# A change to a kernel

A Trainium2 kernel in raw Bass. Each change is traced through the code before it is run; then its result is given, and at the end why.

## The inputs

From the reference program:

~~~python
D_MODEL = 1024
BATCH = 1
SEQ = 512
DEPTH = 2
GRID_W = 64
N_MEM = 256
EPS = 1e-6
POOL_WIDTH = D_MODEL // 2
POOL_GROUPS = 4
POOL_GROUP_W = POOL_WIDTH // POOL_GROUPS
POOL_WINDOWS = (2, 4, 8, 16)
MLA_HEADS = 8
MLA_NOPE = 64
MLA_ROPE = 32
MLA_V = 64
MLA_QK = MLA_NOPE + MLA_ROPE
Q_LORA = D_MODEL // 4
KV_LORA = D_MODEL // 8
ROPE_THETA = 10000.0
Q_BLOCK = 128
W_IN_EVEN = POOL_WIDTH + Q_LORA + KV_LORA + MLA_ROPE
MIX_EVEN = POOL_WIDTH + MLA_HEADS * MLA_V
NA_HEADS = 16
NA_HEAD_DIM = 64
NA_KH = 8
NA_KW = 16
NA_WIDTH = NA_HEADS * NA_HEAD_DIM
MEM_HEADS = 4
MEM_HEAD_DIM = D_MODEL // MEM_HEADS
D_FF = 4 * D_MODEL
CTX_LEN = 256
N_RET_HEADS = 4
RET_HEAD_DIM = 128
N_GLA_HEADS = 4
GLA_KEY_DIM = 64
GLA_VAL_DIM = 128
GLA_GATE_RANK = 16
GLA_GATE_NORM = 16.0
D_FF_2 = 4 * D_MODEL
CHUNK = 64
ROPE_BASE = 10000.0
LN2 = 0.6931471805599453
RET_W = N_RET_HEADS * RET_HEAD_DIM
GLA_K = N_GLA_HEADS * GLA_KEY_DIM
GLA_V = N_GLA_HEADS * GLA_VAL_DIM
MIX_W = RET_W + GLA_V
def setup_inputs(seed=0):
    out = dict(first_inputs(seed))
    for name, value in second_inputs(seed + 1).items():
        if name != "x":
            out[name + "_2"] = value
    return out
def setup_inputs(seed=0):
    import zlib
    import numpy as np
    out = dict(_drawn_inputs(seed))
    spreads = {}
    factors = {'mix_norm_g': 4.163,
     'xattn_norm_g': 8.0,
     'mem_q_g': 8.0,
     'mem_tok_norm_g': 8.0,
     'mem_k_g': 8.0,
     'pool_scale': 4.696,
     'q_lora_g': 8.0,
     'kv_lora_g': 8.0,
     'mla_q_g': 8.0,
     'mla_k_g': 8.0,
     'na_q_g': 8.0,
     'na_k_g': 8.0,
     'na_rpb': 7.082,
     'ctx_2': 2.776,
     'norm1_g_2': 8.0,
     'gla_gate_b_2': 8.0,
     'gla_norm_g_2': 28.604,
     'norm2_g_2': 8.0,
     'final_g_2': 7.203}
    for name, (base, spread) in spreads.items():
        noise = np.random.default_rng([zlib.crc32(name.encode()), seed]).standard_normal(out[name].shape)
        drawn = base * np.exp(spread * noise) if base else spread * noise
        out[name] = jnp.asarray(drawn.astype(out[name].dtype))
    for name, factor in factors.items():
        out[name] = (out[name] * factor).astype(out[name].dtype)
    return out
~~~

## The kernel

This version passes the check below. Parts that the changes do not touch are left out, as marked.

~~~python
from contextlib import ExitStack
import concourse.bass as bass
import numpy as np
from concourse import mybir
F = mybir.dt.float32
R = mybir.dt.float32r
ALU = mybir.AluOpType
ACT = mybir.ActivationFunctionType
AX = mybir.AxisListType.X
EPS = 1e-6
S, C, D = 512, 256, 1024
NEG = -1.0e30
# ... lines 13 to 27 left out
COFF, CN = {}, 0
# ... lines 29 to 34 left out
    def then_inc(self, *label):
        g = self.eng
        g.n += 1
        if self.ins is not None:
            self.ins.then_inc(g.sem, 1)
        g.name(label, g.sem, g.n)
# ... lines 41 to 43 left out
    def then_inc(self, sem, *label):
        g = self.eng
        g.sent[id(sem)] = g.sent.get(id(sem), 0) + 16
        if self.ins is not None:
            self.ins.then_inc(sem, 16)
        g.name(label, sem, g.sent[id(sem)])
# ... lines 50 to 58 left out
    def wait_ge(self, *label):
        if label and self.e is None:
            return
        sem, value = self.counts[label] if label else (self.sem, self.n)
        if self.seen.get(id(sem), 0) < value:
            self.seen[id(sem)] = value
            if self.e is not None:
                self.e.wait_ge(sem, value)
    def matmul(self, o, l, r, start, stop):
        return Issued(self, self.e and self.e.matmul(o, l, r, start=start, stop=stop, skip_group_check=True))
    def transpose(self, o, i, ident):
        return Issued(self, self.e and self.e.transpose(o, i, ident))
    def activation(self, o, i, f, **kw):
        return Issued(self, self.e and self.e.activation(o, i, f, **kw))
# ... lines 73 to 75 left out
    def tensor_tensor(self, o, a, b, op):
        return Issued(self, self.e and self.e.tensor_tensor(o, a, b, op))
    def tensor_scalar(self, o, a, s1, s2, op0, op1=None):
        if op1 is None:
            return Issued(self, self.e and self.e.tensor_scalar(o, a, s1, None, op0))
        return Issued(self, self.e and self.e.tensor_scalar(o, a, s1, s2, op0, op1))
    def scalar_tensor_tensor(self, o, a, s1, b, op0, op1):
        return Issued(self, self.e and self.e.scalar_tensor_tensor(out=o, in0=a, scalar=s1, in1=b, op0=op0, op1=op1))
# ... lines 84 to 103 left out
        self.bank, self.ps, self.t0, self.n, self.opens = bank, ps, t0, n, opens
# ... lines 105 to 107 left out
        self.m, self.c0, self.views = m, c0, views
# ... lines 109 to 118 left out
def program(nc, A, out):
# ... lines 120 to 184 left out
    SQ = [place([128, S]) for _ in range(2)]
# ... lines 186 to 194 left out
    P = [ctx.enter_context(nc.psum_tensor(f"ps{i}", [128, 512], F)) for i in range(8)]
    def cst(name, rows_=128, cols=None):
        o = COFF[name]
        w = dict(CSTS)[name] if cols is None else cols
        return CST[0:rows_, o:o + w]
# ... lines 200 to 209 left out
    def feat(i, ms, segs, c0s=None):
# ... lines 211 to 226 left out
        u.segs = segs
# ... lines 228 to 231 left out
        u.segs, n = segs, len(segs)
# ... lines 233 to 290 left out
        segs = both if l == 0 else lat
# ... lines 292 to 322 left out
    ar = Area(D1)
# ... lines 324 to 329 left out
    ar = Area(D1S)
# ... lines 331 to 333 left out
    E0.PT, E0.V = [ar([128, 4, S]) for _ in range(2)], ar([128, 4, 512])
    E0.R, E0.U, E0.U2 = [ar([128, S + 32]) for _ in range(4)], ar([128, S + 32]), ar([128, S + 32])
    E0.PW, E0.RQ, E0.RQS, E0.NRQ = ar([128, 4, 128]), ar([128, 64]), ar([128, 64]), ar([128, 64])
    ar = Area(pt, pt + 16384)
    E0.CQ, E0.CKV, E0.KR, E0.KSQ, E0.SN = ar([128, 2, S]), ar([128, S]), ar([128, S]), ar([128, S]), ar([128, S])
    E0.WKV = ar([128, 1024])
    ar = Area(HRbase := DYN, D1S)
# ... lines 341 to 345 left out
    ar = Area(D1S)
    O1 = Tiles()
    O1.M = place([128, 2, 8, S], R, ar.at)
    O1.Q, O1.K, O1.V = ar([128, 8, S]), ar([128, 8, S]), ar([128, 4, D])
    O1.SB = [ar([128, 4, 256]) for _ in range(2)]
    O1.PT = [ar([128, 2, S]) for _ in range(2)]
    O1.BT = [ar([128, 272]) for _ in range(2)]
    O1.BE = [ar([128, 512]) for _ in range(2)]
    O1.MASK, O1.RCOL = ar([128, 512]), ar([128, 4])
    O1.EPQ, O1.EPR = (O1.SB[i][:, 0:2, :].rearrange("p a b -> p (a b)") for i in range(2))
    ar = Area(D1S)
    MA = Tiles()
    MA.Q, MA.M = place([128, 8, S], F, ar.at), ar([128, 2, 8, S], R)
    MA.SB = [ar([128, 4, 256]) for _ in range(2)]
    MA.PT = [ar([128, 2, S]) for _ in range(2)]
    def ff_area(T, with_ada):
        ar = Area(DYN + 2 * 8 * T * 4)
        f = Tiles()
        f.HID = [ar([128, 2, 4, T], R) for _ in range(2)]
        if with_ada:
            f.ADA = [ar([128, 2048]) for _ in range(2)]
            f.ACC = [ar([128, 2, 256]) for _ in range(2)]
            f.ACH = [ar([128, 2, 512], R) for _ in range(2)]
            f.ROW = [ar([1, 512]) for _ in range(2)]
# ... lines 370 to 373 left out
    ar = Area(D1)
    CIN = [place([128, D], F, D1 + 49152 + 4096 * i) for i in range(2)]
    T = S + C
    ar = Area(D1)
    H = Tiles()
    H.Q, H.K, gqk = ar([128, 4, T]), ar([128, 4, T]), ar.at
    H.GQ, H.GK, H.MG = ar([128, 2, T]), ar([128, 2, T]), place([128, 4, T], F, gqk)
    H.RG = [place([128, S], F, ar.at + 2048 * i) for i in range(3)]
    H.KT = ar([128, 6, 256])
    H.GV, H.DT, H.UP, H.DEC = ar([128, 6, 512]), ar([33, T]), ar([33, 512]), ar([128, 2, 12])
# ... lines 384 to 392 stand in the diff
    ar = Area(YB + 8192, YB + 16384)
    H.CT, H.GS = ar([128, XR]), [ar([128, 256]) for _ in range(2)]
    ar = Area(HRbase, D1)
    XN = ar([128, 8, S])
    OT = [ar([128, D]) for _ in range(4)]
    RT, MT = ST4[0], ST4[1]
    def ret_tasks(l):
        out_ = []
        for h in range(4):
            out_ += [(h, i, 0, S, i == 0, i == 5) for i in range(6)]
            if l == 0:
                out_ += [(h, i, S, C, i == 4, i == 5) for i in (4, 5)]
        return out_
    def last_task(l, h, z):
        return [y for y, t in enumerate(ret_tasks(l)) if t[0] == h and int(t[2] > 0) == z][-1]
    def head_end(l, h):
        return [y for y, t in enumerate(ret_tasks(l)) if t[0] == h][-1]
    def segs_of(l):
        return both if l == 0 else lat
    def ret_units(l):
        tasks, out_ = ret_tasks(l), []
        steps = ([("var", 0, 2), ("end", 0, 4), ("var", 1, 4), ("end", 1, 6), ("half", 0, 6), ("half", 1, 7)] if l == 0 else
                 [("var", 0, 2), ("end", 0, 4)])
        for h in range(4):
            if h > 0:
                out_.append(("factors", h))
# ... lines 419 to 424 stand in the diff
        return out_ if l == 0 else out_[:-2] + [("half", 2, 0)] + out_[-2:] + [("half", 3, 0)]
    def out_bank(l, h, z):
        return 2 + z if l == 0 else 2 + h % 2
    def ret_bank(l, u):
# ... lines 429 to 435 left out
    def gla_units(l):
        n, out_ = len(gla_work(l)), [("gate", 0, y) for y in range(10)]
        sums = [("sum", x) for x in range(len(gla_sums(l)) + 1)]
        for d in range(2):
            out_ += [("cum", d, j) for j in range(2)] + [("kv", d, c, j) for c in (0, 4, 8) for j in range(2)]
            for y in range(max(n, 10 if d == 0 else 0)):
                if y < n:
                    out_.append(("work", d, y))
                if d == 0 and y < 10:
                    out_.append(("gate", 1, y))
                if d == 1 and y >= 8:
                    out_.append(sums.pop(0))
        return out_ + sums
    def gla_banks(l):
        seq, work = [], gla_work(l)
        for u in gla_units(l):
            if u[0] == "gate" and u[2] < 6:
                seq.append(("gx", u[1], u[2]))
            elif u[0] == "gate" and u[2] < 9:
                seq += [("gend", u[1], i) for i in two(u[2] - 6)]
            elif u[0] in ("cum", "kv"):
                seq += [(*u, z) for z in range(2)]
            elif u[0] == "work":
# ... lines 459 to 463 left out
    def mixed_units(l):
        r, g, out_, y = ret_units(l), gla_units(l), [], 0
# ... lines 466 to 484 left out
    def tensor(pe):
        free = {b: [] for b in range(8)}
        def opening(b):
            for label in free[b]:
                pe.wait_ge(*label)
# ... lines 490 to 493 left out
        def feature(u, x, ready_k, pairs=None):
            wv = weights(u)
            ss = [v.s for v in u.tiles[0].views]
            for pair in u.pairs if pairs is None else pairs:
                for kk in range(u.kc):
                    for label in ready_k(kk, ss):
                        pe.wait_ge(*label)
                    for t in pair:
                        for (a, b) in TERMS:
                            first, last = kk == 0 and (a, b) == (0, 0), kk == u.kc - 1 and (a, b) == (1, 0)
# ... lines 504 to 513 left out
        def tokens(u, x, ready_k):
            wv = weights(u)
            for t in u.tiles:
                v = t.views[0]
                for kk in range(8):
                    for label in ready_k(kk, [int(t.m > 3)]):
                        pe.wait_ge(*label)
                    for (a, b) in TERMS:
                        first, last = kk == 0 and (a, b) == (0, 0), kk == 7 and (a, b) == (1, 0)
# ... lines 523 to 527 left out
        def square_sum(key, bank, n, ks, buf, count=8):
            for k in ks:
                if k == 0:
                    opening(bank)
                pe.wait_ge("square", key, k)
                pe.matmul(P[bank][:, 0:n], cst("ones"), buf[k % 2][:, 0:n], k == 0, k == count - 1).then_inc(
                    "sumsq", key, k)
            free[bank] = [("rs", key)]
        def last_sums(key, segs):
            for s, n in segs:
# ... lines 538 to 540 left out
                for k in (6, 7):
                    pe.wait_ge("square", (key, s), k)
                    pe.matmul(P[6 + s][:, 0:n], cst("ones"), (SQ, SQC)[s][k % 2][:, 0:n], False, k == 7).then_inc("sumsq", (key, s), k)
# ... lines 544 to 563 left out
        def head_sum(key, bank, ones_, n, rows_, bufs):
            opening(bank)
            for j, b in enumerate(bufs):
                pe.wait_ge("hsq", key, j)
                pe.matmul(P[bank][0:rows_, 0:n], ones_, SQ[b][0:rows_, 0:n], j == 0, j == len(bufs) - 1).then_inc(
                    "hss", key, j)
            free[bank] = [("rs", key)]
        def attention(key, nh, nk, scores, sc_ready, sbanks, tbanks, vw, vm, dst, sb, pt, prep):
# ... lines 572 to 585 left out
            for h in range(-1, nh + 1):
                for q in range(4):
                    if h + 1 < nh:
                        for label in sc_ready(h + 1):
                            pe.wait_ge(*label)
# ... lines 591 to 597 left out
                    if h > 0 and q < vm:
                        g, m = h - 1, q
                        bk = 4 + (g + m) % 2
                        r0, r1, _ = dst(g, m)
# ... lines 602 to 635 left out
        def last_down(u, x, ready_k):
# ... lines 637 to 644 left out
            token_sums(SQ[0], ("square", ("fin", 0), 6), False, False).then_inc("sumsq", ("fin", 0), 6)
            token_sums(SQ[1], ("square", ("fin", 0), 7), False, True).then_inc("sumsq", ("fin", 0), 7)
            for i in range(4):
                out_transposes(1, i, (6, 7))
        def feed_forward(ff, tiles, x, ready_k, key, segs, l=None):
# ... lines 650 to 917 left out
    def hybrid_tensor(pe, l, feature, tokens, square_sum, opening, free, normed, project_out, feed_forward):
        nkey, segs, tasks = f"n1_{l}", segs_of(l), ret_tasks(l)
        x = normed(nkey)
        def turn(m):
# ... lines 922 to 927 left out
            pe.matmul(P[bk][:, :], cst("perm2d"), src, True, True).then_inc("rot", l, m)
# ... lines 929 to 956 left out
        def key_scores(y):
            h, i, q0, n, first, last = tasks[y]
# ... lines 959 to 962 left out
            pe.matmul(P[bk][:, 0:n], H.K[:, h, 128 * i:128 * i + 128], H.Q[:, h, q0:q0 + n], True, True).then_inc("rsc", l, y)
            free[bk] = [("decayed", l, y)]
        def values(y):
            h, i, q0, n, first, last = tasks[y]
# ... lines 967 to 972 left out
            pe.wait_ge("decayed", l, y)
            pe.matmul(P[ob][:, 0:n], H.V[:, i, 128 * h:128 * h + 128], SQ[y % 2][:, 0:n], first, last).then_inc("rpv", l, y)
            if last:
                free[ob] = [("square", ("fin", l, h, int(q0 > 0)), 0)]
        def ret(u):
# ... lines 978 to 983 left out
            elif u[0] == "var":
# ... lines 985 to 987 left out
                pe.wait_ge("square", ("fin", l, h, z), 0)
                pe.matmul(P[bk][:, 0:n], cst("ones"), RS[z][:, 0:n], True, True).then_inc("sumsq", ("fin", l, h, z), 0)
# ... lines 990 to 994 left out
        work = gla_work(l)
        def gate(d, y):
# ... lines 997 to 1002 left out
            elif y < 9:
                for i in two(y - 6):
# ... lines 1005 to 1007 left out
                    pe.matmul(P[bk][:, 0:256], cst(("GT", "LT")[d]), H.G[:, i, :], True, True).then_inc("gend", l, d, i)
                    free[bk] = [("gend_out", l, d, i)]
        def cum(d, j):
            for i in range(6):
# ... lines 1012 to 1017 left out
                if i in (3, 5):
                    ins.then_inc("cum", l, d, j, i // 4)
# ... lines 1020 to 1051 left out
        def gla(u):
            if u[0] == "gate":
                gate(*u[1:])
            elif u[0] == "cum":
                cum(*u[1:])
            elif u[0] == "kv":
                kv(*u[1:])
            elif u[0] == "work":
                d, y = u[1:]
                i, par = work[y]
# ... lines 1062 to 1064 left out
                if y + 1 < len(work):
# ... lines 1066 to 1078 left out
                                    H.GS[y % 2][:, 128 * j:128 * j + 128], False, j == 1)
                ins.then_inc("gout", l, d, i, par)
                free[ob] = [("gsum", l, d, i, par)]
            elif u[0] == "sum" and u[1] < len(gla_sums(l)):
                x, (h, z) = u[1], gla_sums(l)[u[1]]
# ... lines 1084 to 1090 stand in the diff
            if u[0] == "product":
                use = U.out2r[l][u[1] // 4]
                feature(use, H.RH, lambda kk, ss: [("clo", l, kk, s) for s in ss], [use.pairs[u[1] % 4]])
        key_scores(0)
        for mixer, u in mixed_units(l):
            {"ret": ret, "gla": gla, "out": out_half}[mixer](u)
        project_out(U.out2[l], HR2[:, :, 4:8, :], lambda kk, ss: [("clo", l, 4 + kk, s) for s in ss], f"n2_{l}", segs)
        feed_forward(U.ff2[l], FF2, HR2, normed(f"n2_{l}"), "n1_1" if l == 0 else "fin", segs)
    def scalar(act):
# ... lines 1100 to 1114 left out
        def square(j, src, n, rows_, label, *after):
# ... lines 1116 to 1119 left out
            act.activation(SQ[j][0:rows_, 0:n], src, ACT.Square).then_inc(*label)
        def squares_of(key, bufs, src, n, ks, after):
            for k in ks:
                if bufs is SQ:
                    square(k % 2, src[:, k, :], n, 128, ("square", key, k), after(k))
                    sq_free[k % 2] = ("sumsq", key, k)
                else:
# ... lines 1127 to 1129 left out
                    act.activation(bufs[k % 2][:, 0:n], src[:, k, :], ACT.Square).then_inc("square", key, k)
        def square_of(key, s, src, n, k, after):
# ... lines 1132 to 1141 left out
            act.activation(o[:, 0:n], src[:, k, :], ACT.Square).then_inc("square", (key, s), k)
# ... lines 1143 to 1146 left out
        def roots(items, inv_n):
            for (key, ps, rows_, r, label) in items:
                if rs_free[r] is not None:
                    act.wait_ge(*rs_free[r])
                act.wait_ge(*label)
                act.activation(RS[r][0:rows_, 0:ps.shape[-1]], ps, ACT.Ln, bias=EP[0:rows_, 0:1], scale=inv_n).then_inc(
                    "ln", key)
            for (key, ps, rows_, r, label) in items:
                act.wait_ge("ln", key)
                o = RS[r][0:rows_, 0:ps.shape[-1]]
                act.activation(o, o, ACT.Exp, scale=-0.5).then_inc("guess", key)
# ... lines 1158 to 1163 left out
        def norm(key, streams, hr, hr_free, cols=None, only=(0, 1), middle={}):
            for s, (ps, n, t0, sh) in enumerate(streams):
# ... lines 1166 to 1168 left out
                for label in hr_free:
                    act.wait_ge(*label)
# ... lines 1171 to 1191 left out
        def scaled_root(key, ps, r, free):
# ... lines 1193 to 1196 left out
            act.activation(RS[r][:, :], RS[r][:, :], ACT.Exp, scale=-0.5).then_inc("guess", key)
            rs_free[r] = free
        def raise_tile(key, gain, k, after, cols=None):
            act.wait_ge(*after)
            if cols is None:
                act.activation(HR1[:, 0, k, :], X[:, k, :], ACT.Copy, scale=vec(gain, k)).then_inc("nhi", key, k, 0)
            else:
# ... lines 1204 to 1206 left out
                act.activation(v, X[:, k, :], ACT.Copy, scale=vec(gain, k)).then_inc("nv", key, k, 0)
                act.wait_ge("nv", key, k, 0)
                act.activation(blocked(HR1[:, 0, k, :]), cols(v), ACT.Copy).then_inc("nhi", key, k, 0)
        def attention(key, nh, nk, sbanks, tbanks, scale, biased, vm, dst, out_hr, sb, pt, prep):
# ... lines 1211 to 1220 left out
            for h in range(-1, nh + 1):
                for q in range(4):
                    if h + 1 < nh:
# ... lines 1224 to 1227 left out
                        if biased:
                            act.activation(o, o, ACT.Exp, bias=st[:, 1:2], scale=1.0, accum_out=st[:, 2:3]).then_inc(
                                "exp", key, g, q)
                        else:
# ... lines 1232 to 1234 left out
                            act.activation(o, ps, ACT.Exp, bias=st[:, 1:2], scale=scale, accum_out=st[:, 2:3]).then_inc(
# ... lines 1236 to 1259 left out
        def feed_forward(ff, tiles, nkey, key, segs, streams, l=None):
            f1, f2 = ff
            at_t, step = [0], [0]
            if l is not None:
                act.activation(tiles.ONES[:, :], cst("ones"), ACT.Copy).then_inc("ones_r", l)
# ... lines 1265 to 1272 left out
            def first_products():
                s = step[0] - 1
                if l is not None and s in mod_first:
# ... lines 1276 to 1279 left out
                    for c in range(2):
                        act.activation(tiles.ACC[b % 2][:, c, :], tiles.ADA[b % 2][:, 0:256], ACT.Copy, scale=SIL[:, 0, c:c + 1]).then_inc(
# ... lines 1282 to 1292 left out
            def up_late(j):
                for u in f1[j]:
# ... lines 1295 to 1301 left out
                    for x, t in enumerate(u.tiles):
                        act.wait_ge("ev", u.n, t.m, 0)
                        act.activation(TMP[x][:, :], TMP[x][:, :], ACT.Square).then_inc("sqr", key, j, t.m, 0)
# ... lines 1305 to 1308 left out
            def up(j):
                if l is not None:
                    return up_late(j)
                for u in f1[j]:
                    start(u)
                    for t in u.tiles:
                        for z, v in enumerate(t.views):
# ... lines 1316 to 1324 left out
                            act.activation(tb, tb, ACT.Square).then_inc("sqr", key, j, t.m, v.s)
# ... lines 1326 to 1368 left out
        act.activation(LG[:, 0:16], vec("decay", 0, 16), ACT.Exp).then_inc("lg_exp")
        act.wait_ge("lg_1m")
        act.activation(LG[:, 32:48], LG[:, 16:32], ACT.Ln).then_inc("lg_ln")
        def x_squares(*ks):
            for k in ks:
# ... lines 1374 to 1377 left out
                act.activation(o[:, :], X[:, k, :], ACT.Square).then_inc("square", ("mix0", 0), k)
# ... lines 1379 to 1409 left out
        act.activation(E0.KSQ[64:96, :], u.tiles[1].views[0].ps[96:128, :], ACT.Square).then_inc("krsq")
# ... lines 1411 to 1426 left out
        for x, (kind, n) in enumerate(latent):
# ... lines 1428 to 1430 left out
            act.activation(squares[x % 4][:, :], ps, ACT.Square).then_inc("psq", x)
# ... lines 1432 to 1435 left out
        act.activation(E0.RQ[:, :], P[6][:, 0:64], ACT.Ln, bias=EP[:, 0:1], scale=1.0 / 96).then_inc("ln", "mlar")
        act.wait_ge("ln", "mlar")
        act.activation(E0.RQ[:, :], E0.RQ[:, :], ACT.Exp, scale=-0.5).then_inc("guess", "mlar")
        sq_free[0] = sq_free[1] = ("psum", 11)
        rs_free[0] = ("kf", 7)
        for i in (0, 2):
            act.wait_ge("val", i)
            act.activation(E0.V[:, i, :], P[latent_banks[i]][:, :], ACT.Copy).then_inc("val_out", i)
# ... lines 1444 to 1449 left out
        for h in range(-1, 9):
            for q in range(4):
                g = h + 1
                if g < 8:
# ... lines 1454 to 1457 left out
                    act.activation(E0.SB[g % 2][:, q, :], P[(4 * g + q) % 3][:, :], ACT.Exp, bias=st[:, 1:2],
                                   scale=E0.RQS[:, 16 * q + g:16 * q + g + 1], accum_out=st[:, 2:3]).then_inc("sfree", "mla", g, q)
# ... lines 1460 to 1467 left out
                if q == 0 and 3 <= h < 7:
                    m = h - 3
                    act.wait_ge("pmix", m)
                    act.activation(E0.M[:, 0, m, :], P[6][:, :], ACT.Copy, scale=vec("pool_s", m)).then_inc("mixed_hi", m)
# ... lines 1472 to 1511 left out
        for b, u in enumerate(U.na_v):
# ... lines 1513 to 1516 left out
            for t in u.tiles:
                if t.m // 2 % 2:
                    act.wait_ge(*ready(u, t))
                    act.wait_ge("rcol")
                    act.activation(O1.V[:, t.m, 256 * b:256 * b + 256], t.views[0].ps, ACT.Copy,
                                   scale=O1.RCOL[:, t.m:t.m + 1]).then_inc("ev", u.n, t.m, 0)
        act.wait_ge(*whole(U.na_v[3]))
        for h in range(-1, 17):
            for q in range(4):
                if h + 1 < 16:
# ... lines 1527 to 1529 left out
                    act.activation(o, o, ACT.Exp, bias=st[:, 0:1], scale=-1.0, accum_out=st[:, 2:3]).then_inc("exp", "na", g, q)
# ... lines 1531 to 1555 left out
        act.activation(RT[:, :], P[6][:, 0:4], ACT.Ln, bias=EP[:, 0:1], scale=1.0 / D).then_inc("ln", "fin")
        act.wait_ge("ln", "fin")
        act.activation(RT[:, :], RT[:, :], ACT.Exp, scale=-0.5).then_inc("guess", "fin")
        act.wait_ge("rs", "fin")
        for i in range(4):
            act.wait_ge("outT", i, 1)
            act.activation(OT[i][:, 512:1024], P[(2, 5, 7, 0)[i]][:, :], ACT.Copy, scale=RT[:, i:i + 1]).then_inc("out_part", i, 1)
    def hybrid_scalar(act, l, start, square, sq_free, rs_free, roots, norm, project_out, feed_forward, early_root):
        nkey, segs, tasks = f"n1_{l}", segs_of(l), ret_tasks(l)
        hr_free = [whole(U.ff[1][1][7][1]) if l == 0 else whole(U.ff2[0][1][7][-1])]
        streams = [(P[6], S, 0, lambda k: MOD[l][:, k, 0:1]), (P[7], C, S, lambda k: MOD[l][:, k, 1:2])]
        norm(nkey, streams, HR2, hr_free, only=(0,), middle={3: lambda: start(U.rg[l][0]), 5: lambda: early_root(nkey, 1, C)})
# ... lines 1568 to 1594 left out
        for t in u.tiles:
            act.wait_ge(*ready(u, t))
            for z, v in enumerate(t.views):
                act.activation(H.GQ[:, t.m, v.t0:v.t0 + v.n], v.ps, ACT.Copy, scale=0.125).then_inc("ev", u.n, t.m, z)
# ... lines 1599 to 1601 left out
        for u in U.rq[l]:
            start(u)
            for t in u.tiles:
                act.wait_ge(*ready(u, t))
                for z, v in enumerate(t.views):
                    act.activation(H.Q[:, t.m, v.t0:v.t0 + v.n], v.ps, ACT.Copy, scale=128 ** -0.5).then_inc("ev", u.n, t.m, z)
        for u in U.rk[l]:
# ... lines 1609 to 1616 stand in the diff
            if b == 1:
                factors(0)
            for t in u.tiles:
                if t.m // 2 % 2:
                    v, st, ps = H.V[:, t.m, 256 * b:256 * b + 256], ST4[4 + t.m % 2], t.views[0].ps
# ... lines 1622 to 1625 left out
                    act.activation(st[:, 2:4], st[:, 0:2], ACT.Copy, scale=-1.0 / 128).then_inc()
                    act.wait_ge()
                    for h in range(2):
                        w = v[:, 128 * h:128 * h + 128]
                        act.activation(w, w, ACT.Identity, bias=st[:, 2 + h:3 + h]).then_inc("centred", l, b, t.m, h)
# ... lines 1631 to 1636 stand in the diff
                    act.wait_ge("rpv", l, last_task(l, h, z))
                    act.wait_ge(*(("fdone", l, h - 1, z) if h > 0 else ("turned", l, 7)))
                    act.activation(TMP[z][:, 0:n], P[out_bank(l, h, z)][:, 0:n], ACT.Copy).then_inc("fcopy", l, h, z)
                    act.activation(RS[z][:, 0:n], P[out_bank(l, h, z)][:, 0:n], ACT.Square).then_inc("square", ("fin", l, h, z), 0)
            elif u[0] == "var":
# ... lines 1642 to 1648 left out
                act.activation(H.SC[:, 0:n], RS[z][:, 0:n], ACT.Square, scale=1.0 / 16).then_inc("guess2", ("fin", l, h, z))
            elif u[0] == "half":
# ... lines 1651 to 1657 left out
        gb, work, sums = gla_banks(l), gla_work(l), gla_sums(l)
        def first_outputs(y):
            i, par = work[y]
            ov = H.O[:, :, 128 * i:128 * i + 128].rearrange("p (x q) k -> p x q k", q=2)[:, :, par, :]
            act.wait_ge("gout", l, 0, i, par)
# ... lines 1663 to 1672 stand in the diff
                act.wait_ge("gx", l, d, i)
                if i >= 2:
                    act.wait_ge("g", l, d, i - 2)
                elif d == 1:
                    act.wait_ge("ke", l, 0, 4 + i)
                act.activation(x, P[gb["gx", d, i]][:, 0:256], ACT.Abs).then_inc("g_abs", l, d, i)
                act.wait_ge("g_abs", l, d, i)
                act.activation(x, x, ACT.Exp, scale=-1.0).then_inc("g_exp", l, d, i)
                act.wait_ge("g_exp", l, d, i)
                act.activation(x, x, ACT.Ln, bias=1.0).then_inc("g_ln", l, d, i)
            elif u[0] == "gate" and u[2] < 9:
                d = u[1]
                for i in two(u[2] - 6):
                    act.wait_ge("gend", l, d, i)
                    act.wait_ge(*(("ke", l, d, i - 2) if i >= 2 else ("g", l, d, 4 + i)))
                    act.activation(H.GT[i % 2][:, 0:256], P[gb["gend", d, i]][:, 0:256], ACT.Exp, scale=1.0 / 16).then_inc(
                        "gend_out", l, d, i)
            elif u[0] == "cum":
                d, j = u[1:]
                act.wait_ge(*whole(U.rv[l][1]))
                for z, (t0, n) in enumerate(both):
                    act.wait_ge("cum", l, d, j, z)
                    if d == 1:
                        act.wait_ge("gout", l, 0, *work[-1])
                    act.activation(H.QD[:, j, t0:t0 + n], P[gb["cum", d, j, z]][:, 0:n], ACT.Exp, scale=1.0 / 16).then_inc(
                        "qd_exp", l, d, j, z)
                    act.activation(H.KI[:, j, t0:t0 + n], P[gb["cum", d, j, z]][:, 0:n], ACT.Exp, scale=-1.0 / 16).then_inc(
                        "ki_exp", l, d, j, z)
            elif u[0] == "sum":
                x = u[1]
                if x < len(sums):
# ... lines 1704 to 1714 stand in the diff
                    g = H.RG[y % 3][:, 0:n]
                    act.wait_ge(*(("gnormed", l, y - 3) if y >= 3 else ("ke", l, 1, 5)))
                    act.wait_ge("sumsq", ("gla", l), y)
                    act.activation(g, P[gb["sum", y]][:, 0:n], ACT.Ln, bias=EP[:, 0:1], scale=1.0 / 128).then_inc("ln", ("gla", l, y))
# ... lines 1719 to 1725 stand in the diff
            h, z = sums[x]
            t0, n = segs[z]
            act.wait_ge("gnormed", l, x)
            act.activation(HR2[:, 0, 4 + h, t0:t0 + n], H.MG[:, h, t0:t0 + n], ACT.Copy, scale=-1.0).then_inc("chi", l, 4 + h, z)
        for mixer, u in mixed_units(l):
            {"ret": ret, "gla": gla, "out": out_half}[mixer](u)
# ... lines 1732 to 1736 left out
        norm(f"n2_{l}", [(P[6 + s], n, (0, S)[s], lambda k, s=s: MOD[l][:, 24 + k, s:s + 1]) for s, (_, n) in enumerate(streams)],
             HR2, [whole(U.out2[l][-1])], middle={3: lambda: start(U.ff2[l][0][0][0])} | (
                 {5: lambda: early_root(f"n2_{l}", 1, C)} if l == 0 else {}))
        feed_forward(U.ff2[l], FF2, f"n2_{l}", "n1_1" if l == 0 else "fin", [n for _, n in segs], streams)
    RANGES = ((640, 1152), (256, 640), (1152, 1408), (0, 256))
# ... lines 1742 to 1747 left out
    def vector(dve):
# ... lines 1749 to 1782 left out
        def norm(key, streams, hr, lo_free=(), cols=None, only=(0, 1), between=None, middle={}):
# ... lines 1784 to 1795 left out
            for x, (k, s) in enumerate(seq):
                ps, n, t0, src, g, sh = streams[s]
                if k == 0:
# ... lines 1799 to 1803 left out
                    for label in lo_free if x == 0 else ():
                        dve.wait_ge(*label)
# ... lines 1806 to 1835 left out
        def attention(key, nh, nk, sbanks, scale, bias, vm, dst, out_hr, sb, prep, biased_by=None):
# ... lines 1837 to 1845 left out
            for h in range(-1, nh + 1):
                if h + 1 == nh:
                    divide(nh - 1, 3)
                for q in range(4):
                    if h + 1 < nh:
# ... lines 1851 to 1854 left out
                        if bias:
# ... lines 1856 to 1859 left out
                            dve.scalar_tensor_tensor(o.rearrange("p (a b) -> p a b", b=64), ps.rearrange("p (a b) -> p a b", b=64),
                                                     scale, biased_by(g, q), ALU.mult, ALU.add).then_inc("sfree", key, g, q)
# ... lines 1862 to 1866 left out
                        dve.tensor_scalar(st[:, 1:2], st[:, 0:1], -1.0 if bias else -scale, None, ALU.mult).then_inc(
# ... lines 1868 to 1878 left out
        def add_to(u, streams, after=None, gain=None, tiles=None):
# ... lines 1880 to 1899 left out
        def feed_forward(ff, tiles, key, streams, l=None, gain=None):
# ... lines 1901 to 1925 left out
            def up(j):
                for u in f1[j]:
                    start(u)
                    first = l is not None and u is f1[0][0]
# ... lines 1930 to 2075 left out
        for i in (1, 3):
            dve.wait_ge("val", i)
            dve.tensor_copy(E0.V[:, i, :], P[latent_banks[i]][:, :]).then_inc("val_out", i)
# ... lines 2079 to 2231 left out
    def hybrid_vector(dve, l, start, newton, norm, add_to, project_out, feed_forward):
        nkey, segs, tasks = f"n1_{l}", segs_of(l), ret_tasks(l)
# ... lines 2234 to 2248 left out
        def turned(m):
# ... lines 2250 to 2252 left out
            dve.tensor_tensor(v, P[6 + m % 2][:, :], H.CT[:, S:2 * S], ALU.mult).then_inc("rotv", l, m)
            dve.tensor_tensor(x, x, H.CT[:, 0:S], ALU.mult).then_inc()
# ... lines 2255 to 2278 left out
        for b, u in enumerate(U.rq[l] + U.rk[l]):
# ... lines 2280 to 2283 left out
                    dve.wait_ge(*ready(u, t))
                    for z, v in enumerate(t.views):
                        dve.tensor_copy(H.K[:, t.m, v.t0:v.t0 + v.n], v.ps).then_inc("ev", u.n, t.m, z)
            if b > 0:
# ... lines 2288 to 2300 stand in the diff
                turned(6)
                turned(7)
                dve.wait_ge("x_away", l)
            start(u)
            if b == 1:
                dve.wait_ge("ret_distance", l)
                factors(0)
            for t in u.tiles:
                if t.m // 2 % 2 == 0:
                    v, st = H.V[:, t.m, 256 * b:256 * b + 256].rearrange("p (h x) -> p h x", h=2), ST4[t.m % 2]
# ... lines 2311 to 2315 left out
                    dve.wait_ge()
                    mean = st[:, 2:4].rearrange("p (h a) -> p h a", a=1).broadcast_to([128, 2, 128])
                    dve.tensor_tensor(v, ps, mean, ALU.subtract).then_inc("ev", u.n, t.m, 0)
        def part(h, c0, n):
            for y, (a, b) in enumerate(RANGES):
# ... lines 2321 to 2335 stand in the diff
                    dve.tensor_tensor(a[:, 0:n], H.CT[:, x1:x1 + n], H.CT[:, x2:x2 + n], ALU.add).then_inc()
                    dve.wait_ge()
                    dve.wait_ge("rsc", l, y)
                    dve.tensor_tensor(a[:, 0:n], ps[:, 0:n], a[:, 0:n], ALU.mult).then_inc("decayed", l, y)
                else:
                    x0 = XOFF + q0 - 128 * i
                    part(h, x0, n)
                    dve.wait_ge("rsc", l, y)
                    dve.tensor_tensor(a[:, 0:n], ps[:, 0:n], H.CT[:, x0:x0 + n], ALU.mult).then_inc("decayed", l, y)
            elif u[0] == "end":
# ... lines 2346 to 2349 left out
                dve.wait_ge("guess2", ("fin", l, h, z))
# ... lines 2351 to 2357 left out
            elif u[0] == "half":
# ... lines 2359 to 2371 left out
        gb, work, sums = gla_banks(l), gla_work(l), gla_sums(l)
# ... lines 2373 to 2376 left out
        def gate(d, y):
            if 0 < y < 7:
                i = y - 1
                dve.wait_ge("g_ln", l, d, i)
                if d == 1:
                    dve.wait_ge("cum", l, 0, 1, 1)
                    dve.wait_ge("gend", l, 0, 5)
                dve.scalar_tensor_tensor(H.G[:, i, :], P[gb["gx", d, i]][:, 0:256], 0.0, H.GT[i % 2][:, 0:256], ALU.min,
                                         ALU.subtract).then_inc("g", l, d, i)
            if y >= 7:
                for i in two(y - 7):
# ... lines 2388 to 2390 left out
                    dve.tensor_tensor(H.KE[:, i, :], H.GT[i % 2][:, 0:256], H.KT[:, i, :], ALU.mult).then_inc("ke", l, d, i)
# ... lines 2392 to 2403 left out
        def states(d, n, j):
            order = chunk_order(d)
            if d == 1 and n == 0:
                dve.wait_ge("gout", l, 0, *work[-1])
# ... lines 2408 to 2417 left out
        def clip(d, y):
            i, par = work[y]
            a = H.GS[y % 2][:, :]
            if y >= 2:
                dve.wait_ge("gout", l, d, *work[y - 2])
            elif d == 1:
                dve.wait_ge("gout", l, 0, *work[y - 2])
# ... lines 2425 to 2431 left out
        def gather(d, y):
            i, par = work[y]
            ov = H.O[:, :, 128 * i:128 * i + 128].rearrange("p (x q) k -> p x q k", q=2)[:, :, par, :]
# ... lines 2435 to 2438 left out
            gv = H.MG[:, :, 128 * i:128 * i + 128].rearrange("p (x q) k -> p x q k", q=2)[:, :, par, :]
# ... lines 2440 to 2442 left out
        def gla(u):
            if u[0] == "gate":
                gate(*u[1:])
            elif u[0] == "cum" and u[2] == 1:
                decays(u[1], 0)
            elif u[0] == "kv":
# ... lines 2449 to 2453 left out
            elif u[0] == "work":
# ... lines 2455 to 2458 left out
                if y + 1 < len(work):
                    clip(d, y + 1)
                if y > 0 and d == 1:
                    gather(d, y - 1)
                if y + 1 == len(work) and d == 1:
                    gather(d, y)
            elif u[0] == "sum" and u[1] >= 1:
                x = u[1] - 1
# ... lines 2467 to 2473 stand in the diff
                dve.wait_ge()
                dve.scalar_tensor_tensor(v, s, -1.5, v, ALU.add, ALU.mult).then_inc("gnormed", l, x)
                if x > 0:
                    gla_low(x - 1)
        def gla_low(x):
# ... lines 2479 to 2481 left out
            dve.scalar_tensor_tensor(HR2[:, 1, 4 + h, t0:t0 + n], H.MG[:, h, t0:t0 + n], -1.0,
                                     HR2[:, 0, 4 + h, t0:t0 + n].bitcast(F), ALU.mult, ALU.subtract).then_inc("clo", l, 4 + h, z)
        for mixer, u in mixed_units(l):
            {"ret": ret, "gla": gla, "out": out_half}[mixer](u)
# ... lines 2486 to 2491 left out
    def gpsimd(pl):
        def add_squares(key, segs):
            for k, s in [(k, s) for k in (1, 2, 3) for s in range(len(segs))] + [(k, s) for s in range(len(segs)) for k in (4, 5)]:
                n = segs[s]
                if k == 1:
                    pl.wait_ge("square", (key, s), 0)
                else:
                    pl.wait_ge("added", (key, s), k - 1)
                pl.wait_ge("square", (key, s), k)
                pl.tensor_tensor(RS[s][:, 0:n], RS[s][:, 0:n], (SQ, SQC)[s][k % 2][:, 0:n], ALU.add).then_inc(
                    "added", (key, s), k)
        for k in range(1, 6):
            if k == 1:
                pl.wait_ge("square", ("mix0", 0), 0)
            else:
                pl.wait_ge("added", ("mix0", 0), k - 1)
            pl.wait_ge("square", ("mix0", 0), k)
# ... lines 2509 to 2567 left out
        for l in range(2):
# ... lines 2569 to 2582 left out
            for mixer, u in mixed_units(l):
                if mixer == "ret" and u[0] == "task" and u[1] in [head_end(l, h) for h in range(4)]:
                    h = ret_tasks(l)[u[1]][0]
                    pl.wait_ge("gates_away", l, 0)
                    pl.wait_ge("rsc", l, u[1])
                    pl.dma_start(H.K[:, h, 0:nt], away[:, 0, h, 0:nt]).then_inc(s_gback[l][h], "gate_back", l, h)
                    if h == 3:
                        pl.wait_ge("rpv", l, u[1])
# ... lines 2591 to 2599 left out
                if mixer == "gla" and u == ("work", 1, 0):
# ... lines 2601 to 2604 left out
                    pl.dma_start(H.MG[:, :, 0:nt], away[:, 1, :, 0:nt]).then_inc(s_mback[l], "gate_back", l, 4)
            if l == 0:
                pl.wait_ge("decay_log", l, 3, 3)
# ... lines 2608 to 2611 left out
    def sync(sp):
# ... lines 2613 to 2618 left out
        def row_in(l, key):
# ... lines 2620 to 2622 left out
            sp.dma_start(SQ[1][0:24, :], A["mod_rows"][l]).then_inc(s_mod, "mod_in", l)
# ... lines 2624 to 2637 left out
        sp.dma_start(CST[:, :], A["cst"]).then_inc(s_first)
# ... lines 2639 to 2692 left out
        for l in range(2):
# ... lines 2694 to 2696 left out
            sp.dma_start(H.CT[:, 0:S], A["cos2d"]).then_inc(s_ret[l])
            sp.dma_start(H.CT[:, S:2 * S], A["sin2d"]).then_inc(s_ret[l], "ret_rope", l)
# ... lines 2699 to 2701 left out
            sp.dma_start(H.DR[:, :], A["drel"]).then_inc(s_drel[l], "ret_distance", l)
# ... lines 2703 to 2711 left out
    with nc.Block() as blk:
        @blk.sync
        def _(e):
            sync(Engine(e, s_sp, counts))
        @blk.tensor
        def _(e):
            tensor(Engine(e, s_pe, counts))
        @blk.scalar
        def _(e):
            scalar(Engine(e, s_act, counts))
        @blk.vector
        def _(e):
            vector(Engine(e, s_dve, counts))
        @blk.gpsimd
        def _(e):
# ... lines 2727 to 2773 left out
    ar = (row[None, :] * fr[:, None]).astype(f4).astype(np.float64)
# ... lines 2775 to 2841 left out
~~~

## The check

Each version is built for the chip and then run in the instruction-level simulator with its race detector on. The run must end, and the outputs must be finite and agree with the reference within bounds. A version can fail by a data race, a semaphore race, a deadlock, NaN or inf, wrong values, a read of memory that it has not written, or a refusal by the build. The simulator fills memory that was never written with NaN and refuses most reads of bytes that still belong to an earlier tile.

## Change 1, to the kernel above

~~~diff
--- before.py
+++ after.py
@@ -384,9 +384,8 @@
     ar = Area(HRbase, D1)
     H.G, H.QD, H.KI = ar([128, 6, 256]), ar([128, 2, T]), ar([128, 2, T])
     H.KE, H.STT, H.O = ar([128, 6, 256]), ar([128, 2, 12, 128]), ar([128, 4, T])
-    H.GSQ = [H.G[:, 2 * i:2 * i + 2, :].rearrange("p a b -> p (a b)") for i in range(2)]
     ar = Area(XB, YB)
-    H.V, H.GT = ar([128, 6, 512]), [ar([128, S]) for _ in range(2)]
+    H.V, H.GT, H.CN = ar([128, 6, 512]), [ar([128, 256]) for _ in range(2)], ar([128, 512])
     ar = Area(YB, YB + 8192)
     H.DR, H.SC = ar([128, XR]), ar([128, S])
     H.RH = place([128, 2, 4, T], R, D1)
@@ -419,6 +418,8 @@
             for x, y in enumerate(y for y, t in enumerate(tasks) if t[0] == h):
                 out_.append(("task", y))
                 out_ += [(s, h - 1, z) for s, z, w in steps if h > 0 and w == x]
+                if h < 3 and x == 3:
+                    out_.append(("ahead", h + 1))
                 if l == 1 and h > 1 and x == 1:
                     out_.append(("half", h - 2, 0))
         out_ += [("task", len(tasks))] + [(s, 3, z) for s, z, _ in steps]
@@ -1084,7 +1085,7 @@
                 bk = gb[u]
                 opening(bk)
                 pe.wait_ge("square", ("gla", l), x)
-                pe.matmul(P[bk][:, 0:segs[z][1]], cst("ones"), H.GSQ[x % 2][:, 0:segs[z][1]], True, True).then_inc(
+                pe.matmul(P[bk][:, 0:segs[z][1]], cst("ones"), SQ[x % 2][:, 0:segs[z][1]], True, True).then_inc(
                     "sumsq", ("gla", l), x)
                 free[bk] = [("mean", ("gla", l, x))]
         def out_half(u):
@@ -1609,8 +1610,12 @@
             start(u)
         def factors(h):
             for y, (c0, c1) in enumerate(RANGES):
-                act.wait_ge("decay_log", l, h, y)
-                act.activation(H.CT[:, c0:c1], H.CT[:, c0:c1], ACT.Exp).then_inc("decay", l, h, y)
+                if y == 0 and h > 0:
+                    act.wait_ge("decayed", l, head_end(l, h - 1))
+                    act.activation(H.CT[:, c0:c1], H.CN[:, :], ACT.Copy).then_inc("decay", l, h, 0)
+                else:
+                    act.wait_ge("decay_log", l, h, y)
+                    act.activation(H.CT[:, c0:c1], H.CT[:, c0:c1], ACT.Exp).then_inc("decay", l, h, y)
         act.wait_ge("x_away", l)
         for b, u in enumerate(U.rv[l]):
             start(u)
@@ -1631,6 +1636,9 @@
         def ret(u):
             if u[0] == "factors":
                 factors(u[1])
+            elif u[0] == "ahead":
+                act.wait_ge("ahead_log", l, u[1])
+                act.activation(H.CN[:, :], H.CN[:, :], ACT.Exp).then_inc("ahead", l, u[1])
             elif u[0] == "task" and u[1] - 1 in [head_end(l, h) for h in range(4)]:
                 h = tasks[u[1] - 1][0]
                 for z, (t0, n) in enumerate(segs):
@@ -1663,10 +1671,8 @@
             act.activation(ov, P[gb["gout", 0, y]][:, 0:256].rearrange("p (h k) -> p h k", h=2), ACT.Copy).then_inc(
                 "gsum", l, 0, i, par)
         def gla(u):
-            if u[0] == "work" and u[1] == 0 and u[2] > 0:
-                first_outputs(u[2] - 1)
-            if u == (("cum", 1, 0) if len(work) > 10 else ("gate", 1, len(work) - 1)):
-                first_outputs(len(work) - 1)
+            if u[0] == "work" and u[1] == 0:
+                first_outputs(u[2])
             if u[0] == "gate" and u[2] < 6:
                 d, i = u[1:]
                 x = H.GT[i % 2][:, 0:256]
@@ -1704,11 +1710,10 @@
                     h, z = sums[x]
                     t0, n = segs[z]
                     act.wait_ge("gsum", l, 1, *work[min(len(work), (8, 12)[z]) - 1])
-                    act.wait_ge("gend", l, 1, 5)
-                    act.wait_ge("cum", l, 1, 1, 1)
+                    act.wait_ge("rpv", l, len(tasks) - 1)
                     if x >= 2:
                         act.wait_ge("gnormed", l, x - 2)
-                    act.activation(H.GSQ[x % 2][:, 0:n], H.O[:, h, t0:t0 + n], ACT.Square).then_inc("square", ("gla", l), x)
+                    act.activation(SQ[x % 2][:, 0:n], H.O[:, h, t0:t0 + n], ACT.Square).then_inc("square", ("gla", l), x)
                 if 0 < x <= len(sums):
                     y = x - 1
                     n = segs[sums[y][1]][1]
@@ -1719,7 +1724,7 @@
                     act.wait_ge("ln", ("gla", l, y))
                     act.activation(g, g, ACT.Exp, scale=-0.5).then_inc("guess", ("gla", l, y))
                     act.wait_ge("guess", ("gla", l, y))
-                    act.activation(H.GSQ[y % 2][:, 0:n], g, ACT.Square, scale=1.0 / 16).then_inc("guess2", ("gla", l, y))
+                    act.activation(SQ[y % 2][:, 0:n], g, ACT.Square, scale=1.0 / 16).then_inc("guess2", ("gla", l, y))
                 if x >= 2:
                     gla_high(x - 2)
         def gla_high(x):
@@ -2288,13 +2293,15 @@
                 turned(2 * b - 2)
                 turned(2 * b - 1)
         def factors(h):
+            for y, (c0, c1) in enumerate(RANGES):
+                if y > 0 or h == 0:
+                    dve.wait_ge()
+                    decay_log(h, H.CT[:, c0:c1], H.DR[:, c0:c1], "decay_log", l, h, y)
+        def decay_log(h, v, r, *label):
             lf, lb = LG[:, 8 * l + h:8 * l + h + 1], LG[:, 8 * l + 4 + h:8 * l + 5 + h]
-            for y, (c0, c1) in enumerate(RANGES):
-                v, r = H.CT[:, c0:c1], H.DR[:, c0:c1]
-                dve.wait_ge()
-                dve.tensor_scalar(v, r, lb, None, ALU.mult).then_inc()
-                dve.wait_ge()
-                dve.scalar_tensor_tensor(v, r, lf, v, ALU.mult, ALU.min).then_inc("decay_log", l, h, y)
+            dve.tensor_scalar(v, r, lb, None, ALU.mult).then_inc()
+            dve.wait_ge()
+            dve.scalar_tensor_tensor(v, r, lf, v, ALU.mult, ALU.min).then_inc(*label)
         for b, u in enumerate(U.rv[l]):
             if b == 0:
                 start(u)
@@ -2321,15 +2328,25 @@
                 if a < c0 + n and c0 < b:
                     dve.wait_ge("decay", l, h, y)
         def ret(u):
-            if u[0] == "factors":
-                factors(u[1])
+            if u[0] == "ahead":
+                h = u[1]
+                c0, c1 = RANGES[0]
+                dve.wait_ge()
+                if h > 1:
+                    dve.wait_ge("decay", l, h - 1, 0)
+                decay_log(h, H.CN[:, :], H.DR[:, c0:c1], "ahead_log", l, h)
             elif u[0] == "task" and u[1] < len(tasks):
                 y = u[1]
                 h, i, q0, n, first, last = tasks[y]
                 a, ps = SQ[y % 2], P[ret_bank(l, ("score", y))]
                 if y >= 2:
                     dve.wait_ge("rpv", l, y - 2)
-                if q0 == 0 and i >= 4:
+                if first and q0 == 0 and h > 0:
+                    dve.wait_ge("ahead", l, h)
+                    dve.wait_ge("rsc", l, y)
+                    dve.tensor_tensor(a[:, 0:n], ps[:, 0:n], H.CN[:, 0:n], ALU.mult).then_inc("decayed", l, y)
+                    factors(h)
+                elif q0 == 0 and i >= 4:
                     x1, x2 = XOFF + 256 - 128 * (i - 4), XOFF - 512 - 128 * (i - 4)
                     part(h, x1, n)
                     part(h, x2, n)
@@ -2467,7 +2484,7 @@
                 h, z = sums[x]
                 t0, n = segs[z]
                 dve.wait_ge("gmul", l, *work[min(len(work), (8, 12)[z]) - 1])
-                v, r, s = H.MG[:, h, t0:t0 + n], H.RG[x % 3][:, 0:n], H.GSQ[x % 2][:, 0:n]
+                v, r, s = H.MG[:, h, t0:t0 + n], H.RG[x % 3][:, 0:n], SQ[x % 2][:, 0:n]
                 dve.wait_ge("guess2", ("gla", l, x))
                 dve.scalar_tensor_tensor(s, P[gb["sum", x]][:, 0:n], 128 * EPS, s, ALU.add, ALU.mult).then_inc("mean", ("gla", l, x))
                 dve.scalar_tensor_tensor(v, v, vec(f"gla_g{l}"), r, ALU.mult, ALU.mult).then_inc()
~~~

### Trace

1. The diff, hunk by hunk.
 - Area hunk: `H.GSQ` (views of `H.G`) goes; `H.GT` shrinks from two [128, S] to two [128, 256]; `H.CN` [128, 512] is added in `Area(XB, YB)`.
 - `ret_units`: adds `("ahead", h + 1)` after the unit at x == 3 for h < 3.
 - PE `sum`: the moving operand becomes `SQ[x % 2]`.
 - ACT `factors`: for y == 0, h > 0, a copy of `H.CN` into `H.CT[:, 640:1152]` after `decayed` of `head_end(l, h-1)`.
 - ACT `ret`: a branch `ahead` that applies Exp to `H.CN`.
 - ACT `gla`: `first_outputs(u[2])` now runs in the same work unit.
 - ACT `sum`: squares and `guess2` go to `SQ`; waits on `gend` and `cum` are replaced by `rpv` of the last task.
 - DVE `factors`/`decay_log`: split; range 0 is skipped for h > 0.
 - DVE `ret`: `ahead` builds logs in `H.CN`; the first task of each head h > 0 multiplies by `H.CN`, then runs `factors(h)`.
 - DVE `sum`: `s` is `SQ[x % 2]`.

2. Space. Old `H.GT` took 2 × 2048 = 4096 bytes a partition. New: 2 × 1024 + 2048 = 4096. The total is equal. All printed uses of `H.GT` slice `[:, 0:256]`, so the shrink loses nothing printed. `H.CN` lies over the upper half of the old area, whose bytes belong to X before `x_away`; its first write comes in a ret unit, after DVE's `dve.wait_ge("x_away", l)`. Closed.

3. Width. `RANGES[0]` is (640, 1152), 512 columns, equal to `H.CN`. The first task of a head is (h, 0, 0, S, True, False): x0 = XOFF + 0 - 0 and n = 512. Is XOFF 640? XOFF's line is left out. With i from 0 to 5, q0 = 0, the plain branch covers i 0 to 3: x0 = XOFF - 128i, down to XOFF - 384, through XOFF - 384 + 512. For i = 4, x1 = XOFF + 256 and x2 = XOFF - 512; for i = 5, x1 = XOFF + 128 and x2 = XOFF - 640. The lowest is XOFF - 640, and the ranges start at 0; the highest end is XOFF + 256 + 512, and the ranges end at 1408. Both give XOFF = 640. So the first task uses exactly 640..1152, and the copy agrees.

4. Unit order, l = 0. Tasks of head 0 are x = 0..7 (6 + 2). For h = 0: task 0, 1, 2, 3, ("ahead", 1), task 4..7. For h = 1: ("factors", 1), task 8, the `var`/`end` steps at x = 2 to 7, ("ahead", 2) after task 11 and the steps of x = 3. l = 1: six tasks, x = 3 exists; ahead follows task 3 of each head.
 The `l == 1` tail `out_[:-2] + [("half", 2, 0)] + out_[-2:]` is at the end and not shifted by the insertions.

5. Does every engine ignore or handle `ahead`? ACT's and DVE's `ret` handle it. PE's `ret` has printed `elif u[0] == "var"` after left-out lines; its full chain is left out. `factors` units already reached PE and needed no action there if the chain names units. `mixed_units` interleaves by lines left out; whatever it yields is the same list for every engine. The body of `ret_bank` is in left-out lines; if it goes by unit kind, an extra kind adds no bank.

6. DVE `ahead`, h = 1, between task 3 and task 4 of head 0. It writes `H.CN` with `tensor_scalar`, then own-count wait, then `scalar_tensor_tensor` → `ahead_log`. The inputs `H.DR` and LG are already read by `factors(0)`. For h > 1 it waits `("decay", l, h - 1, 0)`: ACT's copy out of `H.CN` of head h-1. That is the last ACT reader; the DVE reader (first task of h-1) is earlier on DVE and `dve.wait_ge()` waits on DVE's own count. ACT's Exp in `ahead` for h-1 precedes that copy. Closed for h = 2, 3. For l = 1, h = 1: the last reader of layer 0's CN is ACT's `("decay", 0, 3, 0)`, read through `part` by DVE tasks of head 3; and the bytes were X in between, with `x_away` again. Closed.

7. ACT `ahead` waits `ahead_log`, writes Exp, signals `("ahead", l, h)`. DVE's first task of head h waits on `ahead` and `rsc`, reads PSUM and CN, and writes `SQ[y % 2]` with `decayed`; the `rpv` y-2 wait stands above. One PSUM input, one SBUF. Legal.

8. ACT `factors(h)`, h > 0, at unit ("factors", h), before task head_end + 1. y = 0: waits `decayed` of `head_end(l, h-1)`, so every DVE read of CT[640:1152] by the earlier head is finished, if DVE's earlier completions are ordered. `decayed` is a rising count on one DVE semaphore (`g.n`), and the DVE queue is strict FIFO, so the value covers earlier ones. The copy reads CN after ACT's own Exp: is there an ACT self wait? The Exp signalled `("ahead", l, h)`; ACT itself has no printed wait on `ahead` before `act.activation(H.CT[:, c0:c1], H.CN[:, :], ACT.Copy)`.
 Does another wait imply it? `act.wait_ge("decayed", l, head_end(l, h-1))` is on a DVE count. For l = 0, h = 1, that is task 7, whose own waits do not name ACT's Exp of CN: tasks 4 to 7 wait `decay` of head 0. DVE waits on `ahead` only in task 8, after `decayed` 7. So here, gla units aside, no chain from the Exp's completion to the Copy's start runs through `decayed`.

9. Are there ACT own-count waits between? The kernel's ACT code does carry them for same-engine reads: `act.wait_ge("ln", key)` before `act.activation(o, o, ACT.Exp, ...)`, `act.wait_ge("g_abs", ...)`, `act.wait_ge("guess", ("gla", l, y))`. The Trainium skill states, on the Vector engine page, that a same-engine read-after-write is not made safe by the pipeline drain, and names a ScalarE accumulator output read stale by the next op. So an own wait is the convention, and the question is whether a later ACT own wait falls between `ahead` and `factors(h)` on every layer. Units between in `ret_units`: task 4..7 (l = 0), on which ACT has no work for h = 0, since ACT's task branch fires only for `u[1] - 1` in head ends, that is task 8. But `mixed_units` interleaves gla units.

10. Interleaved gla units. A `gate` unit with u[2] < 6 does `act.wait_ge("g_abs", l, d, i)` after its Abs; ACT's count rises monotonically and the own wait at a higher value covers the earlier Exp. A `cum` unit waits only on PE signals, `gout` among them for d = 1. The interleave ratio is left out (lines 466 to 484). gla begins with 10 gates of d = 0, six with own waits, then cum, kv, then work mixed with gates of d = 1. Four ret units stand between ahead 1 and factors 1 at l = 0, two at l = 1. An indirect cover is possible too: a DVE result consumed by ACT that itself waited on a later ACT signal, such as `("gend", ...)` → `ke` → `gend_out`: ACT's wait `("ke", l, d, i - 2)` follows DVE's use of `gend_out`.

11. Later heads. For h = 2, l = 0: after ahead 2 come, for head 1, the steps at x = 4 (`var` 1, `end` 0), x = 6, 7.ACT's `var` for (1, 1) comes at x = 4, after `ahead` at x = 3. Its printed tail, `H.SC` from `RS[z]` with `guess2`, ends a root chain whose middle (1642 to 1648) is left out. For layer 1 the steps are only `("var", 0, 2)` and `("end", 0, 4)`: `var` comes before `ahead`, and ACT has no printed work in `end`. So in layer 1 `ret_units` itself puts no own wait between the Exp and the Copy, and only gla units can.

12. Which gla units stand in the layer 1 gap of h = 3? Between lie tasks x = 4, 5 of head 2 and one `end`. gla units for d = 1 of kind `work` give ACT nothing at all in the printed branches, and `kv` and `cum` have no own-count wait in ACT. A `gate` 8 of d = 1 waits `("ke", l, 1, i - 2)`, which reflects the `gend_out` of the unit before. A cover through DVE needs DVE to meet a newer ACT signal before `decayed` of task 17, such as `gend_out` in `gate` 9. No line of `factors` or `ahead` guarantees this; it would rest on the interleave alone, which is left out.

13. `first_outputs(u[2])`. ACT waits `gout(l, 0, i, par)` in the work unit that makes it on PE. PE's unit y, for y > 0, needs DVE's `clip` of y, issued at unit y - 1, and ACT results of earlier units. The output overwrite of `H.O` is per chunk and distinct. Old trailing calls for the last chunk are removed with the lag, so each y is copied once. Closed.

14. ACT `sum`: `SQ[x % 2]` is written after `rpv` of the last task, which is PE's last read of SQ in retention; DVE's writes are ordered before PE's reads. Later x waits `gnormed` x - 2, DVE's last read of that slot. PE reads after `square`, ACT's `guess2` write comes after `sumsq` y. Waits on `gend` and `cum` belonged to `H.G` and go with it. A possible hang: if `mixed_units` puts `sum` 0 before the unit issuing the last `values`, PE would wait on `square` while ACT waits on `rpv`. The order is left out.

15. ACT `factors(h)` waits `decay_log` y = 1..3, now issued by DVE inside the first task of head h, while ACT sits in the earlier unit. DVE needs `ahead` (earlier on ACT), `rsc` and `rpv` y - 2, none of which needs ACT's later units in printed lines. DVE's gate work lags ACT's by a unit (`i = y - 1`). No cycle is shown.

16. DVE `factors(h)` rewrites CT[256:640] and the rest after `dve.wait_ge()`, so its own reads of the last head are done. Range 0 is left to ACT's copy, read after `part`'s wait on `decay`. Closed.

17. Weighing. Values, widths and space agree. The one new access with no direct order is ACT's Copy reading `H.CN` after ACT's Exp writes it, with `("ahead", l, h)` awaited by DVE alone; every comparable printed ACT pair has an own wait. Interleaved gate waits may order it for some heads. The hang in step 14 ranks below it. The forecast is a data race on `H.CN`, with a pass close behind if the interleave happens to cover each gap.

Verdict before the run: it fails with a data race (chance of passing: 45 in 100).

### Result

The version failed with a data race.

~~~text
RaceCondition: Single-core race (core 0)
READ(t126_174) without proper synchronization with prior op WRITE(t126_174) which is Activation instruction #1870, but this READ is only synchronized with Activation instructions through #1869.
Prior Instruction I-21718 : ACT Activation wait:S[dve_done]>=3047 out=[dt.float32@t126_174_set:[[512, 128], [1, 512]]] in=[dt.float32@t126_174_set:[[512, 128], [1, 512]], 0, 1, 0] func=ActivationFunctionType.Exp  update:S[act_done]++1
Current Instruction I-21722 : ACT Activation wait:S[dve_done]>=3065 out=[dt.float32@t130_178_set+640:[[1408, 128], [1, 512]]] in=[dt.float32@t126_174_set:[[512, 128], [1, 512]], 0, 1, 0] func=ActivationFunctionType.Copy  update:S[act_done]++1
~~~

## Trying a fix

Step 8 of the trace found this fault. Instruction #1870 (I-21718) is the Exp of unit `ahead`, the prior write of `t126_174`; I-21722 is the Copy of `factors(h)`, waiting only on `dve_done` 3065 and ordered through #1869. It needs ACT's own wait on `("ahead", l, h)`.

~~~diff
--- before.py
+++ after.py
@@ -1613,4 +1613,6 @@
                 if y == 0 and h > 0:
                     act.wait_ge("decayed", l, head_end(l, h - 1))
+                    act.wait_ge("ahead", l, h)
+                    act.wait_ge("ahead", l, h)
                     act.activation(H.CT[:, c0:c1], H.CN[:, :], ACT.Copy).then_inc("decay", l, h, 0)
                 else:
~~~

The wait names the Exp's own count, so the Copy starts after the write for every head and layer, however the units interleave. The Exp stands earlier in ACT's queue, so the wait adds no cycle and changes no count. What remains is a second fault hidden behind the first: the order of `sum` against the last `values`, or the shared `SQ` buffers. A pass is more likely than not. Chance of passing: 72 in 100.

The patched version passed the check.

The run confirms that the wait orders the Copy behind the Exp in the simulator; the version was not run on a chip. It cures the fault and keeps the whole change, giving up only a start of the Copy before the Exp completes. The patch holds the wait twice; `wait_ge` skips a count already in `seen`, so the second emits nothing. The second fault that the forecast feared did not show.

## Why change 1 failed

The rule comes from the message, with the code's own-engine waits as its convention: a read needs a wait on its own engine's write, on a later count of that engine, or on something that depends on the write, or else an explicit drain. Before the change, ACT's in-place Exp on `H.CT` followed `decay_log`, and DVE's writes there followed its waits on `decay`.

For the chip, the Trainium skill's Vector engine page measures stale same-engine reads, including a ScalarE accumulator output used as the next op's `scale`, and the tail of a tile just written. The measured cases are not this ScalarE tile pair with its gap, so harm is unsettled (not run).

The trace in hindsight. Steps 8 and 9 decided it. Step 12 rested on the unseen interleave of `mixed_units`; the message settles that at least one gap lacked cover, though it does not print the head or layer. Steps 3 (XOFF inferred), 5, 14 and 15 also leaned on left-out lines; the patched version passed, so the hang of step 14 does not occur in the simulator. Step 11 says "ACT has no printed work in `end`"; ACT's `ret` chain is only partly printed, so any use of this rests on unseen lines. Step 11 also misnames a unit: `ret_units` emits `(s, h - 1, z)`, so the `var` at x = 4 of head 1's loop is `("var", 0, 1)`, not (1, 1); the forecast does not turn on it. Step 4 says that in layer 1 `ahead` follows task 3 of each head; the line `if h < 3 and x == 3:` leaves out head 3. The forecast does not turn on that either.

To carry over. When a change makes an engine read back a buffer that it wrote itself some units earlier, look for a wait on that write's increment or on a later increment of the same engine; a wait on another engine's count serves only if that count depends on the write.
